# A change to a kernel

A Trainium2 kernel in raw Bass. Each change is traced through the code before it is run; then its result is given, and at the end why.

## The inputs

From the reference program:

~~~python
D_MODEL = 1024
BATCH = 1
SEQ = 128
DEPTH = 1
DEC_BATCH = 1
DEC_SEQ = 512
PAST_LEN = 128
GRID_W = 64
N_HEADS = 8
N_KV_HEADS = 2
GROUP = N_HEADS // N_KV_HEADS
HEAD_DIM = 64
ATTN_WIDTH = N_HEADS * HEAD_DIM
KV_WIDTH = N_KV_HEADS * HEAD_DIM
WINDOW = 128
BLOCK = 128
ROPE_THETA = 10000.0
AXIS_DIM = HEAD_DIM // 2
AXIS_FREQS = AXIS_DIM // 2
CONV_CH = D_MODEL - ATTN_WIDTH
CONV_K = 31
CONV_PAD = CONV_K // 2
IN_WIDTH = ATTN_WIDTH + 2 * KV_WIDTH + 2 * CONV_CH
MIX_WIDTH = ATTN_WIDTH + CONV_CH
N_KEYS = 128
N_EXPERTS = N_KEYS * N_KEYS
PEER_HEADS = 8
PEER_QDIM = 256
PEER_HALF = PEER_QDIM // 2
PEER_TOPK = 16
PEER_TOKEN_BLOCK = 128
EPS = 1e-6
kernel_name = "hybrid_dit_swa_conformer_peer_step"
_drawn_inputs = setup_inputs
def setup_inputs(seed: int = 0) -> dict:
    key = jax.random.key(seed)
    ks = jax.random.split(key, 24)
    f = jnp.float32
    n = lambda k, shape, s: jax.random.normal(k, shape, f) * s
    return {
        "x_prompt": n(ks[0], (BATCH, SEQ, D_MODEL), 1.0),
        "x_sample": n(ks[1], (DEC_BATCH, DEC_SEQ, D_MODEL), 1.0),
        "cache_k": n(ks[2], (DEC_BATCH, DEPTH, PAST_LEN, N_KV_HEADS, HEAD_DIM), 1.0),
        "cache_v": n(ks[3], (DEC_BATCH, DEPTH, PAST_LEN, N_KV_HEADS, HEAD_DIM), 1.0),
        "c": n(ks[4], (DEC_BATCH, D_MODEL), 1.0),
        "c_ctx": n(ks[5], (D_MODEL,), 1.0),
        "norm1": 1.0 + n(ks[6], (DEPTH, D_MODEL), 0.01),
        "norm2": 1.0 + n(ks[7], (DEPTH, D_MODEL), 0.01),
        "w_ada": n(ks[8], (DEPTH, D_MODEL, 6 * D_MODEL), 0.5 * D_MODEL ** -0.5),
        "b_ada": n(ks[9], (DEPTH, 6 * D_MODEL), 0.02),
        "w_in": n(ks[10], (DEPTH, D_MODEL, IN_WIDTH), D_MODEL ** -0.5),
        "w_out": n(ks[11], (DEPTH, MIX_WIDTH, D_MODEL), MIX_WIDTH ** -0.5),
        "q_norm": 1.0 + n(ks[12], (DEPTH, HEAD_DIM), 0.01),
        "k_norm": 1.0 + n(ks[13], (DEPTH, HEAD_DIM), 0.01),
        "attn_sink": n(ks[14], (DEPTH, N_HEADS), 0.5),
        "conv_dw": n(ks[15], (DEPTH, CONV_K, CONV_CH), CONV_K ** -0.5),
        "conv_dw_b": n(ks[16], (DEPTH, CONV_CH), 0.02),
        "conv_ln_g": 1.0 + n(ks[17], (DEPTH, CONV_CH), 0.01),
        "conv_ln_b": n(ks[18], (DEPTH, CONV_CH), 0.02),
        "conv_pw": n(ks[19], (DEPTH, CONV_CH, CONV_CH), CONV_CH ** -0.5),
        "peer_wq": n(ks[20], (DEPTH, D_MODEL, PEER_HEADS * PEER_QDIM), D_MODEL ** -0.5),
        "peer_keys": n(ks[21], (DEPTH, PEER_HEADS, 2, N_KEYS, PEER_HALF), PEER_HALF ** -0.5),
        "peer_u": n(ks[22], (DEPTH, N_EXPERTS, D_MODEL), D_MODEL ** -0.5),
        "peer_v": n(ks[23], (DEPTH, N_EXPERTS, D_MODEL), 1.0),
    }
def setup_inputs(seed=0):
    import zlib
    import numpy as np
    out = dict(_drawn_inputs(seed))
    spreads = {}
    factors = {'cache_k': 3.197,
     'cache_v': 11.356,
     'norm1': 5.718,
     'norm2': 11.131,
     'q_norm': 8.0,
     'k_norm': 5.518,
     'attn_sink': 8.0,
     'conv_dw_b': 4.348,
     'conv_ln_g': 36.58,
     'conv_ln_b': 17.754}
    for name, (base, spread) in spreads.items():
        noise = np.random.default_rng([zlib.crc32(name.encode()), seed]).standard_normal(out[name].shape)
        drawn = base * np.exp(spread * noise) if base else spread * noise
        out[name] = __import__('jax').numpy.asarray(drawn.astype(out[name].dtype))
    for name, factor in factors.items():
        out[name] = (out[name] * factor).astype(out[name].dtype)
    return out
~~~

## The kernel

This version passes the check below. Parts that the changes do not touch are left out, as marked.

~~~python
from contextlib import ExitStack
import concourse.bass as bass
from concourse import mybir
F32 = mybir.dt.float32
F32R = mybir.dt.float32r
BF16 = mybir.dt.bfloat16
U32 = mybir.dt.uint32
ACT = mybir.ActivationFunctionType
ALU = mybir.AluOpType
AX_X = mybir.AxisListType.X
P = 128
D = 1024
DC = D // P
T_L, T_P = 512, 128
N = T_L + T_P
TILES = N // P
# ... lines 17 to 19 left out
N_DENSE = TILES - N_GATHER
ND = N_DENSE * P
# ... lines 22 to 26 left out
NY = T_L + PAD + T_P
YP = T_L + PAD
# ... lines 29 to 38 left out
RING = 4
N_ADA1, N_IN, N_ADA2, N_PW, N_OUT, N_WQ, N_ADA3 = 16, 14, 24, 4, 8, 16, 8
S_ADA1, S_IN, S_PW, S_OUT, S_WQ, S_ADA3, S_END = 0, 16, 54, 58, 66, 82, 90
# ... lines 42 to 56 left out
M_SH1, M_SC1, M_G1, M_SH2, M_SC2, M_G2 = (8 * i for i in range(6))
# ... lines 58 to 65 left out
NG = ND // TG
QUAD = 4
def attention_units():
    units = []
    for t in (TP, *range(T_L // P)):
        if t == TP:
            spans, m0 = [(0, True, TP, 1)], 2
        elif t == 0:
            spans, m0 = [(0, True, 0, 2), (2, False, 0, 1)], 2
        elif t == T_L // P - 1:
# ... lines 76 to 83 left out
TAP_OPS = TAPS + 1
def build(nc, x_in, wblk, vecs, consts, kctx, vctx, keys, table, ublk, vtab, y_out, o_k, o_v):
    ctx = ExitStack()
    with ctx:
        def sb(name, shape, dt=F32):
            return ctx.enter_context(nc.sbuf_tensor(name, shape, dt))
        def sem(name):
            return ctx.enter_context(nc.semaphore(name))
        x = sb("x", [P, DC, N])
        vec = sb("vec", [P, V_END])
        con = sb("con", [P, C_END])
# ... lines 95 to 100 stand in the diff
        ef = sb("ef", [P, TILES, SLOTS])
        h2tok = sb("h2tok", [P, N_GATHER, D])
        bestf = sb("bestf", [P, TILES, 2, TOP])
        top = sb("top", [P, TILES, TOP])
        topi = sb("topi", [P, TILES, TOP], U32)
        topf = sb("topf", [P, TILES, TOP], BF16)
        den = sb("den", [P, TILES * PH])
        mx, nm, sd, rs, es, rd = (sb(n, [P, 3, 4]) for n in ("mx", "nm", "sd", "rs", "es", "rd"))
        ixr = sb("ixr", [P, 2, 8], U32)
        av, ge, cf = (sb(n, [P, GB]) for n in ("av", "ge", "cf"))
        eT = sb("eT", [P, ND], U32)
        e1T, e2T, gT = (sb(n, [P, ND]) for n in ("e1T", "e2T", "gT"))
        slab = sb("slab", [P, 38400])
        def view(c0, *shape):
            n = 1
            for k in shape:
                n *= k
            flat = slab[:, c0:c0 + n]
            names = "abcd"[:len(shape)]
            if len(shape) == 1:
                return flat
            return flat.rearrange(f"p ({' '.join(names)}) -> p {' '.join(names)}", **dict(zip(names, shape)))
        h = view(0, DC, N)
        ring = view(5120, RING, DC, P)
        keyT = view(9216, SB, P)
        lead = [view(5120 + 1024 * j, DC, P) for j in range(14)] + [view(21872 + 1024 * j, DC, P) for j in range(2)]
        z = view(11264, QK, N)
        GLW = PAD + T_L + PAD + T_P + PAD
        gl = view(14464, CC, GLW)
        y = view(17204, CC, NY)
        sm = (view(19824, 4, 512), view(21872, 4, 512), view(36352, 4, 512))
        diag = view(35328, 2, 4, P)
        pt = view(23920, 2, 4, 4, P)
        mix = view(28016, DC, N)
        vtok = view(33136, TILES, P)
        rb = view(33776, NY)
        rq = view(34432, N)
        kc = view(35072, P)
        vc = view(35200, P)
        zsq = view(28016, QK, N)
# ... lines 141 to 146 stand in the diff
        scr = view(25344, 2, TILES, P)
        hit = view(13824, TILES, CAND, TOP)
        place = view(22784, TILES * TOP * CAND // 2).bitcast(BF16).rearrange("p (t n k) -> p t n k", t=TILES, n=CAND)
        cand, cand2, eid = view(17824, TILES, CAND), view(18080, TILES, CAND), view(35456, TILES, CAND)
        hit_last = view(35712, N_GATHER, CAND, TOP)
        half, half_last = view(22784, TILES, TOP, CAND // 2), view(37312, N_GATHER, TOP, CAND // 2)
        ex = view(18608, TILES, PH, TOP)
        count = view(19248, CAND * TOP // 2).bitcast(BF16).rearrange("p (n k) -> p n k", n=CAND)
        accs = (view(9216, 2, D), view(23552, 2, D))
        e1u, e2u = (view(33792 + n, ND).bitcast(U32) for n in (0, ND))
        gnT, away = view(34560, ND), view(34944, 4, KEYS)
# ... lines 158 to 162 left out
        wgt = view(36864, 4, ND)
# ... lines 164 to 166 left out
        whi, uhi, vhi = split("whi", 0, [P, 2, ND]), split("uhi", 768, [P, 2, DC, P]), split("vhi", 3072, [P, 2, D])
        ulo, vlo, wlo = split("ulo", 5120, [P, 4, DC, P]), split("vlo", 19456, [P, 4, D]), split("wlo", 36864, [P, 4, ND])
        hhi, hlo = split("hhi", 27648, [P, DC, ND]), split("hlo", 30720, [P, DC, ND])
        g_dram = nc.dram_tensor("g_dram", [KEYS // QUAD, P, NG, QUAD * TG], F32).ap()
        psum = ctx.enter_context(nc.psum_tensor("psum", [P, 8, 512], F32))
        def bank(b, n=1):
            return psum[:, b:b + n, :].rearrange("p a n -> p (a n)")
        ld_vec = sem("ld_vec"); ld_x = sem("ld_x"); ld_con = sem("ld_con"); ld_sel = sem("ld_sel"); ld_key = sem("ld_key"); cond_zero = sem("cond_zero"); ones_set = sem("ones_set"); cond_set = sem("cond_set")
        mod_set = sem("mod_set"); row_copied = sem("row_copied"); ada_tp = sem("ada_tp"); blk_done = sem("blk_done")
        squares = sem("squares"); sums = sem("sums"); sums_read = sem("sums_read"); inverse = sem("inverse"); root = sem("root"); piled = sem("piled")
        scaled = sem("scaled"); h_ready = sem("h_ready"); lin_act = sem("lin_act"); lin_dve = sem("lin_dve"); spread = sem("spread")
        znorm = sem("znorm"); rd_set = sem("rd_set"); rot_done = sem("rot_done"); rot_read = sem("rot_read"); qk_ready = sem("qk_ready"); sc_done = sem("sc_done")
        sc_read = sem("sc_read"); mx_ready = sem("mx_ready"); ex_done = sem("ex_done"); p_ready = sem("p_ready"); tp_done = sem("tp_done")
# ... lines 180 to 186 stand in the diff
        g_made = sem("g_made"); g_first = sem("g_first"); g_laid = sem("g_laid"); hsplit = sem("hsplit"); uhi_set = sem("uhi_set"); ulo_set = sem("ulo_set")
        vhi_set = sem("vhi_set"); vlo_set = sem("vlo_set"); act_done = sem("act_done"); gel_set = sem("gel_set"); w_set = sem("w_set")
        whi_set = sem("whi_set"); wlo_set = sem("wlo_set"); out_done = sem("out_done"); row_used = sem("row_used")
        ix_copied = sem("ix_copied"); dots = sem("dots"); gelued = sem("gelued"); coef = sem("coef"); acc_set = sem("acc_set")
        summed = sem("summed"); evacuated = sem("evacuated"); fin_tp = sem("fin_tp"); fin_read = sem("fin_read"); stored = sem("stored")
        kv_stored = sem("kv_stored")
        lead_in = [sem(f"lead_in{i}") for i in range(N_ADA1)]
        ring_in = [sem(f"ring_in{i}") for i in range(RING)]
        u_in, v_in, g_in, g_out = ([sem(f"{n}{i}") for i in range(2)] for n in ("u_in", "v_in", "g_in", "g_out"))
        row_in = [sem(f"row_in{i}") for i in range(GR)]
        block = ctx.enter_context(nc.Block())
# ... lines 198 to 200 left out
        lin, stat = (bank(0, 2), bank(2, 2)), bank(4, 2)
# ... lines 202 to 211 left out
        def _(sp):
            def load(blk, n):
                def one(j, i=None):
                    at = blk + j
                    src = wblk[at] if i is None else wblk[bass.ds(i * RING + at, 1)].rearrange("a p c n -> (a p) c n")
                    sp.wait_ge(blk_done, at - RING + 1 if i is None else i * RING + (at - RING + 1))
                    sp.dma_start(ring[:, at % RING], src).then_inc(ring_in[at % RING], 16)
                whole = n // RING
                with sp.Fori(0, whole) as i:
                    for j in range(RING):
                        one(j, i)
                for j in range(whole * RING, n):
# ... lines 224 to 230 left out
            for j in range(RING):
                sp.wait_ge(blk_done, j + 1)
# ... lines 233 to 235 left out
            load(S_IN + RING, S_OUT - S_IN - RING)
# ... lines 237 to 245 left out
            def load_quad(q_, odd, last=False):
                sp.wait_ge(act_done, 4 * q_ - 2)
                u_pair(0, bass.ds(2 * q_, 1))
                sp.wait_ge(out_done, 4 * q_ - 2)
                v_pair(0, bass.ds(2 * q_, 1))
                sp.wait_ge(act_done, 4 * q_)
                u_pair(1, bass.ds(2 * q_ + 1, 1))
                if not last:
                    sp.wait_ge(w_set, 4 * q_)
                    weights_quad(1 - odd, bass.ds(q_ + 1, 1))
                sp.wait_ge(out_done, 4 * q_)
                v_pair(1, bass.ds(2 * q_ + 1, 1))
# ... lines 258 to 261 left out
            sp.wait_ge(blk_done, S_END)
# ... lines 263 to 267 left out
            sp.wait_ge(g_laid, ND // 4)
# ... lines 269 to 288 left out
        def _(pe):
            def weights(seq, i=None):
                if seq < N_ADA1:
                    pe.wait_ge(lead_in[seq], 16)
                    return lead[seq]
                n = 16 * ((seq - N_ADA1) // RING + 1)
                pe.wait_ge(ring_in[seq % RING], n if i is None else i * 16 + n)
                return ring[:, seq % RING]
            def ada(seq, b, j0=0, j1=ADA_G):
                for j in range(j0, j1):
                    w = weights(seq + j - j0)
# ... lines 300 to 302 left out
                    last.then_inc(blk_done, 1)
# ... lines 304 to 308 left out
            def both(dst, w, src, l0, p0, start, stop):
                pe.matmul(dst[:, 0:512], w, src[:, l0:l0 + T_L], start=start, stop=stop)
                return pe.matmul(dst[:, 512:N], w, src[:, p0:p0 + T_P], start=start, stop=stop)
            def column_sum(src, chunks, k):
                if k:
                    pe.wait_ge(sums_read, k)
                for c in range(chunks):
                    last = both(stat, ones[:], src[:, c, :], 0, T_L, c == 0, c == chunks - 1)
                last.then_inc(sums, 1)
            def linear(dst, w, src, chunks=DC, p0=T_L, fresh=None):
                for c in range(chunks):
                    if fresh is not None:
                        pe.wait_ge(h_ready, fresh + c + 1)
                    last = both(dst, w[:, c, :], src[:, c, :], 0, p0, c == 0, c == chunks - 1)
                last.then_inc(blk_done, 1)
# ... lines 324 to 327 left out
            for g in range(groups1):
                ada(S_ADA1 + ADA_G * g, g)
                if g == 0:
                    pe.wait_ge(squares, 1)
# ... lines 332 to 337 left out
            def spread_root(c):
                pe.wait_ge(sums_read, 2) if c < 1 else pe.wait_ge(znorm, c)
                both(stat, con[0:2 * QK, C_SPREAD + P * c:C_SPREAD + P * (c + 1)], rq[0:2 * QK, :], 0, T_L, True, True).then_inc(spread, 1)
            def rotate(c):
# ... lines 342 to 344 left out
                pe.matmul(psum[:, 6, :], con[:, C_ROT:C_ROT + P], z[:, c, 0:T_L], start=True, stop=True).then_inc(rot_done, 1)
            def root_sums():
                pe.wait_ge(ld_con, 48)
                pe.wait_ge(lin_act, B_QK + 1)
                pe.wait_ge(sums_read, 1)
                for c in range(QK):
                    last = both(stat[0:2 * QK], con[:, C_SUM + 10 * c:C_SUM + 10 * c + 10], zsq[:, c, :], 0, T_L, c == 0, c == QK - 1)
                last.then_inc(sums, 1)
            for b, (kind, _) in enumerate(IN_KINDS):
                if b >= 2:
                    pe.wait_ge(lin_act, b - 1)
                w = weights(in_block(b))
                if kind == "v":
                    for t in range(TILES):
                        for c in range(DC):
                            last = pe.matmul(lin[b % 2][:, t * P:(t + 1) * P], h[:, c, t * P:(t + 1) * P], w[:, c, :],
                                             start=(c == 0), stop=(c == DC - 1))
                    last.then_inc(blk_done, 1)
                elif b == B_LAST:
                    pe.wait_ge(root, 2)
                    spread_root(0)
                    pe.wait_ge(mod_set, N_MID)
                    for c in range(DC):
                        last = both(lin[b % 2], w[:, c, :], h[:, c, :], 0, T_L, c == 0, c == DC - 1)
                        if c == DC - 1:
                            last.then_inc(blk_done, 1)
# ... lines 371 to 373 left out
                else:
                    linear(lin[b % 2], w, h, fresh=None if b else 0)
# ... lines 376 to 427 left out
            def conv_sum(src):
                for c in range(CC):
                    pe.matmul(psum[:, 4, :], ones[:], src[:, c, 0:512], start=(c == 0), stop=(c == CC - 1))
                    last = pe.matmul(psum[:, 5, 0:NY - 512], ones[:], src[:, c, 512:NY], start=(c == 0), stop=(c == CC - 1))
                last.then_inc(sums, 1)
# ... lines 433 to 435 left out
            pe.wait_ge(lin_act, N_IN)
# ... lines 437 to 440 left out
            for un in range(N_UNITS):
# ... lines 442 to 448 left out
                if un == N_UNITS - 1:
                    pe.wait_ge(sums_read, 3)
                    pe.wait_ge(squares, 2)
# ... lines 452 to 456 left out
            pe.wait_ge(attn_ready, N_UNITS)
            for b in range(N_PW):
                if b >= 2:
                    pe.wait_ge(lin_act, N_IN + b - 1)
                linear(lin[b % 2], weights(S_PW + b), y, CC, YP)
            pe.wait_ge(lin_act, N_IN + N_PW)
            def out_blocks(i, first):
                for j in range(RING):
                    pe.wait_ge(lin_dve, max(j - 1, 0) + 1 if first else i * RING + j)
                    linear(lin[j % 2], weights(S_OUT + j, None if first else i), mix)
            pe.wait_ge(mod_set, 1 + N_MID)
# ... lines 468 to 478 stand in the diff
                if i is None:
                    if b >= 2:
                        pe.wait_ge(sk_read, b - 1)
                else:
                    pe.wait_ge(sk_read, i * RING + (b - 1))
                kt = keyT[:, b, :] if i is None else keyT[:, bass.ds(i * RING + b, 1), :].rearrange("p a n -> p (a n)")
                for k, t in enumerate(ORDER):
                    b0 = 4 + 2 * (b % 2) + k // 4
# ... lines 487 to 500 stand in the diff
            key_scores(SB - 1)
            for k in range(N_GATHER):
                t = ORDER[k]
                for half in range(2):
                    for c in range(4):
                        last = pe.transpose(psum[:, 2 * k + half, c * P:(c + 1) * P], h[:, 4 * half + c, t * P:(t + 1) * P], ident)
                    last.then_inc(h2_tp, 1)
            pe.wait_ge(sk_read, SB)
            for g in range(N_ADA3 // ADA_G):
                ada(S_ADA3 + ADA_G * g, 4 + g)
            pe.wait_ge(row_copied, groups1 + (N_ADA2 + N_ADA3) // ADA_G)
# ... lines 512 to 522 left out
            for b in range(ND // 4):
# ... lines 524 to 531 left out
                if b == ND // 8:
                    pe.wait_ge(slot_set, N_DENSE)
                    pe.wait_ge(hsplit, 2)
                    pe.wait_ge(ulo_set, 2)
                if b >= ND // 8:
                    n, c, k = early[b - ND // 8]
                    w, m = ((uhi[:, n], hhi), (uhi[:, n], hlo), (ulo[:, n], hhi))[k]
                    last = pe.matmul(psum[:, n, 0:ND], w[:, c, :], m[:, c, :], start=(c == 0 and k == 0), stop=(c == DC - 1 and k == 2))
                    if c == DC - 1 and k == 2:
                        last.then_inc(act_done, 1)
            def activations(n, jj):
# ... lines 543 to 547 left out
                for c in range(DC):
                    for w, m in ((uhi[:, b], hhi), (uhi[:, b], hlo), (ulo[:, jj % 4], hhi)):
                        last = pe.matmul(psum[:, b, 0:ND], w[:, c, :], m[:, c, :], start=(m_ == 0), stop=(m_ == 3 * DC - 1))
# ... lines 551 to 563 left out
            pe.wait_ge(g_laid, ND // 4)
# ... lines 565 to 586 left out
        def _(act):
            def add_shift(half, col):
                for c in range(DC):
                    act.wait_ge(scaled, DC * half + c + 1)
                    act.activation(h[:, c, 0:T_L], h[:, c, 0:T_L], ACT.Identity, bias=mod[:, col + c, 0:1])
                    act.activation(h[:, c, T_L:N], h[:, c, T_L:N], ACT.Identity, bias=mod[:, col + c, 1:2]).then_inc(h_ready, 1)
# ... lines 593 to 596 left out
            act.activation(h, x[:], ACT.Square).then_inc(squares, 1)
            def copy_rows(done, dst, b):
                act.wait_ge(blk_done, done)
                act.copy(dst, psum[:, b, :]).then_inc(row_copied, 1)
            groups1 = N_ADA1 // ADA_G
            for g in range(groups1):
                copy_rows(S_ADA1 + ADA_G * (g + 1), modrow[0][:, g], g)
                if g == groups1 - 2:
                    act.wait_ge(inverse, 1)
                    act.activation(rb[:, 0:N], rb[:, 0:N], ACT.Sqrt).then_inc(root, 1)
            add_shift(0, M_SH1)
            for b, (kind, c) in enumerate(IN_KINDS):
                act.wait_ge(blk_done, in_block(b) + 1)
                src = lin[b % 2][:, 0:N]
                if kind == "v":
                    act.copy(vtok.rearrange("p t n -> p (t n)"), src).then_inc(lin_act, 1)
                elif kind in "kq":
                    act.copy(z[:, c, :], src)
                    act.activation(zsq[:, c, :], src, ACT.Square).then_inc(lin_act, 1)
                else:
                    left, right, func = (ga, gap, ACT.Copy) if kind == "a" else (gg, ggp, ACT.Sigmoid)
                    act.activation(left[:, c, :], src[:, 0:T_L], func)
                    act.activation(right[:, c, :], src[:, T_L:N], func).then_inc(lin_act, 1)
# ... lines 620 to 622 left out
                elif b % 2 == 0 and g:
                    act.wait_ge(ada_tp, 1 + g)
                    for j in range(ADA_G):
                        col = M_G1 + ADA_G * (g - 1) + j
                        last = act.activation(mod[:, col, :], psum[:, 6 if g < N_MID else 7, 2 * j:2 * j + 2], ACT.Identity, bias=V(V_BADA + col))
                    last.then_inc(mod_set, 1)
                if b == B_QK:
                    act.wait_ge(inverse, 2)
                    act.activation(rq[0:2 * QK, :], rq[0:2 * QK, :], ACT.Sqrt).then_inc(root, 1)
            def exps(un):
                b, nk = un % 3, UNITS[un][4]
                act.wait_ge(mx_ready, un + 1)
                for j in range(4):
                    act.activation(sm[b][:, j, 0:nk * P], sm[b][:, j, 0:nk * P], ACT.Exp, bias=nm[:, b, j:j + 1], accum_out=rs[:, b, j:j + 1])
                act.activation(es[:, b, :], sd[:, b, :], ACT.Exp).then_inc(ex_done, 1)
            def lay(un):
# ... lines 639 to 641 left out
                for j in range(4):
                    k, at = 4 * un + j, 2 * (j % 2) + j // 2
                    act.wait_ge(tp_done, k + 1)
                    act.copy(pt[:, un % 2, 0:nk, at, :], psum[:, 2 * (k % 2), 0:nk * P].rearrange("p (k n) -> p k n", k=nk)).then_inc(tp_read, 1)
            def mixed(un):
                t, pair, _, _, _ = UNITS[un]
                act.wait_ge(pv_done, un + 1)
                act.copy(mix[:, 2 * pair:2 * pair + 2, t * P:(t + 1) * P],
                         psum[:, 1 + 2 * (un % 2), 0:2 * P].rearrange("p (h n) -> p h n", h=2)).then_inc(attn_ready, 1)
            exps(0)
            for un in range(N_UNITS):
                if un + 1 < N_UNITS:
                    exps(un + 1)
                else:
                    act.wait_ge(centred, CC)
                    act.activation(view(0, CC, NY), y, ACT.Square).then_inc(squares, 1)
# ... lines 658 to 660 left out
            act.wait_ge(inverse, 3)
            act.activation(rb, rb, ACT.Sqrt).then_inc(root, 1)
            mixed(N_UNITS - 1)
            for c in range(CC):
                act.wait_ge(yscaled, c + 1)
                act.activation(y[:, c, :], y[:, c, :], ACT.Silu, bias=V(V_LB + c), scale=V(V_LG + c)).then_inc(y_ready, 1)
            act.dma_start(o_k, z[:, 0, T_L:N]).then_inc(kv_stored, 16)
            act.dma_start(o_v, vtok[:, TP, :]).then_inc(kv_stored, 16)
            for b in range(N_PW):
                act.wait_ge(blk_done, S_PW + b + 1)
                act.copy(mix[:, QC + b, :], lin[b % 2][:, 0:N]).then_inc(lin_act, 1)
# ... lines 672 to 685 stand in the diff
                    act.copy(q[:, j, :], lin[j % 2][:, 0:N]).then_inc(lin_act, 1)
            queries(0, True)
            with act.Fori(1, N_WQ // RING) as i:
                queries(i, False)
            for k in range(N_GATHER):
                for half in range(2):
                    act.wait_ge(h2_tp, 2 * k + half + 1)
                    act.copy(h2tok[:, k, 512 * half:512 * (half + 1)], psum[:, 2 * k + half, :]).then_inc(h2_tok, 1)
            for g in range(N_ADA3 // ADA_G):
                copy_rows(S_ADA3 + ADA_G * (g + 1), modrow[2][:, g], 4 + g)
            def u_lead(n, jj, first=False):
                act.wait_ge(u_in[jj // 2 % 2], n * 4 - 4 * (jj % 4) + 16)
                if not (first and jj < 2):
                    act.wait_ge(act_done, n - 1)
                act.copy(uhi[:, jj % 2], uraw[:, jj // 2 % 2, jj % 2]).then_inc(uhi_set, 1)
            act.wait_ge(shifted, 1)
            act.activation(ex, ex, ACT.Exp).then_inc(exped, 1)
            act.wait_ge(hsplit, 2)
            for n in range(2):
                u_lead(n, n, True)
            for k in range(N_DENSE):
                t = ORDER[N_GATHER + k]
                act.wait_ge(by_slot, k + 1)
                act.copy(eT[:, t * P:(t + 1) * P], psum[:, k, 0:P]).then_inc(slot_number, 1)
                act.copy(gT[:, t * P:(t + 1) * P], psum[:, k, P:2 * P])
                act.activation(gnT[:, t * P:(t + 1) * P], psum[:, k, P:2 * P], ACT.Copy, scale=-1.0).then_inc(slot_set, 1)
            def distance(b):
# ... lines 713 to 715 left out
                act.activation(away[:, b % 4, :], con[:, C_IOTA:C_IOTA + KEYS], ACT.Abs, bias=e2T[:, col:col + 1], scale=-1.0).then_inc(away_set, 1)
            def hot_row(b):
# ... lines 718 to 721 left out
                act.activation(hot_b[:, b % 4, 3, :], away[:, b % 4, :], ACT.Relu, bias=gT[:, col:col + 1], scale=gnT[:, col:col + 1])\
# ... lines 723 to 728 left out
            for b in range(ND // 4):
                if b + 3 < ND // 4:
                    distance(b + 3)
                if b + 2 < ND // 4:
# ... lines 733 to 737 left out
                act.copy(gbuf[:, group % 2, :, 4 * m:4 * m + 4],
                         psum[:, 4 + b % 4, :].rearrange("p (t k) -> p k t", t=4)).then_inc(g_laid, 1)
            gwf = gw[:].rearrange("p t s -> p (t s)")
            def v_lead(n, jj, first=False):
                act.wait_ge(v_in[jj // 2 % 2], n * 4 - 4 * (jj % 4) + 16)
                if not (first and jj < 2):
                    act.wait_ge(out_done, n - 1)
                act.copy(vhi[:, jj % 2, :], vraw[:, jj // 2 % 2, jj % 2, :]).then_inc(vhi_set, 1)
            def gelu(n, jj):
                act.wait_ge(act_done, n + 1)
                act.activation(wgt[:, jj % 4, :], psum[:, jj % 2, 0:ND], ACT.Gelu).then_inc(gel_set, 1)
            def w_lead(n, jj):
                act.wait_ge(w_set, n + 1)
                act.copy(whi[:, jj % 2, :], wgt[:, jj % 4, :]).then_inc(whi_set, 1)
            def coefficients(n, jj, static=False):
                for e in range(2):
# ... lines 754 to 757 left out
                    g_col = slice(2 * n + e, 2 * n + e + 1) if static else bass.ds(2 * n + e, 1)
                    act.activation(cf[:, at:at + 1], gwf[:, g_col], ACT.Copy, scale=ge[:, at:at + 1]).then_inc(coef, 1)
# ... lines 760 to 784 left out
            for t in range(N_DENSE):
# ... lines 786 to 788 left out
                act.copy(final_src(k), bank(2 + 2 * ORDER[k], 2)).then_inc(evacuated, 1)
        @block.vector
        def _(v):
# ... lines 792 to 797 left out
            def read_mod(k, b, n, col):
                v.wait_ge(ada_tp, k)
                bias = V(V_BADA + col, n).unsqueeze(2).broadcast_to([P, n, 2])
                v.tensor_tensor(mod[:, col:col + n, :], psum[:, b, 0:2 * n].rearrange("p (c k) -> p c k", k=2), bias, ALU.add).then_inc(mod_set, 1)
                v.wait_ge(mod_set, k)
            def norm_gain(half, scale_col, norm_col):
                for k in range(2):
                    step(v.scalar_tensor_tensor(out=gain[:, half, k, :], in0=mod[:, scale_col:scale_col + DC, k], scalar=1.0,
                                                in1=V(norm_col, DC), op0=ALU.add, op1=ALU.mult))
                settle()
            def inverse_mean(k, r, src, width):
                v.wait_ge(sums, k)
                v.tensor_scalar(r, src, 1.0 / width, EPS, ALU.mult, ALU.add).then_inc(sums_read, 1)
                v.wait_ge(sums_read, k)
                v.reciprocal(r, r).then_inc(inverse, 1)
            def rms_scale(half, root_k):
                v.wait_ge(root, root_k)
                for c in range(DC):
                    v.scalar_tensor_tensor(out=h[:, c, 0:T_L], in0=x[:, c, 0:T_L], scalar=gain[:, half, 0, c:c + 1], in1=rb[:, 0:T_L],
                                           op0=ALU.mult, op1=ALU.mult)
                    v.scalar_tensor_tensor(out=h[:, c, T_L:N], in0=x[:, c, T_L:N], scalar=gain[:, half, 1, c:c + 1], in1=rb[:, T_L:N],
                                           op0=ALU.mult, op1=ALU.mult).then_inc(scaled, 1)
            def taps(c, k0, k1):
                for k in range(k0, k1):
                    src, dst = gl[:, c, k:k + NY], rb if k % 2 else y[:, c, :]
                    w = V(V_CW + TAPS * c + k)
                    if k == 0:
                        ins = v.tensor_scalar(dst, src, w, V(V_CB + c), ALU.mult, ALU.add)
                    elif k == 1:
                        v.wait_ge(conv_step, TAP_OPS * c)
                        ins = v.tensor_scalar(dst, src, w, None, ALU.mult)
                    else:
                        v.wait_ge(conv_step, TAP_OPS * c + k - 1)
                        ins = v.scalar_tensor_tensor(out=dst, in0=src, scalar=w, in1=dst, op0=ALU.mult, op1=ALU.add)
                    ins.then_inc(conv_step, 1)
                if k1 == TAPS:
                    v.wait_ge(conv_step, TAP_OPS * c + TAPS)
                    v.tensor_tensor(y[:, c, :], y[:, c, :], rb, ALU.add).then_inc(conv_step, 1)
            def gate(c, ready):
                v.wait_ge(lin_act, ready)
                step(v.tensor_tensor(gl[:, c, PAD:PAD + T_L], ga[:, c], gg[:, c], ALU.mult))
                step(v.tensor_tensor(gl[:, c, 2 * PAD + T_L:GLW - PAD], gap[:, c], ggp[:, c], ALU.mult))
                settle()
            v.sem_inc(lin_dve, 1)
            v.wait_ge(ld_vec, 16)
            v.wait_ge(ld_x, 16)
            inverse_mean(1, rb[:, 0:N], stat[:, 0:N], D)
# ... lines 845 to 848 left out
            step(v.memset(gl[:, :, PAD + T_L:2 * PAD + T_L], 0.0))
# ... lines 850 to 853 left out
            def unit_root(c):
                v.wait_ge(spread, c + 1)
                v.scalar_tensor_tensor(out=z[:, c, :], in0=z[:, c, :], scalar=V(V_QG if c else V_KG), in1=stat[:, 0:N],
                                       op0=ALU.mult, op1=ALU.mult).then_inc(znorm, 1)
            def place_turn(c):
# ... lines 859 to 861 left out
                step(v.tensor_tensor(rope[:, c % 2, 0, :], z[:, c, 0:T_L], con[:, C_COS:C_COS + T_L], ALU.mult))
                v.wait_ge(rot_done, c + 1)
                v.tensor_tensor(rope[:, c % 2, 1, :], psum[:, 6, :], con[:, C_SIN:C_SIN + T_L], ALU.mult).then_inc(rot_read, 1)
                settle()
                v.wait_ge(rot_read, c + 1)
                v.tensor_tensor(z[:, c, 0:T_L], rope[:, c % 2, 0, :], rope[:, c % 2, 1, :], ALU.add).then_inc(qk_ready, 1)
            inverse_mean(2, rq[0:2 * QK, :], stat[0:2 * QK, 0:N], HD)
# ... lines 869 to 874 left out
            def mask_and_max(un):
# ... lines 876 to 881 left out
                for j in range(4):
                    v.wait_ge(sc_done, 2 * un + j // 2 + 1)
                    v.tensor_tensor_reduce(out=sm[b][:, j, 0:w], in0=psum[:, 4 + j, 0:w], in1=con[:, C_MASK + m0 * P:C_MASK + m0 * P + w], scale=SCALE,
                                           scalar=sink[:, j:j + 1], op0=ALU.add, op1=ALU.max, accum_out=mx[:, b, j:j + 1]).then_inc(sc_read, 1)
                v.wait_ge(sc_read, 4 * un + 4)
                step(v.tensor_scalar(nm[:, b, :], mx[:, b, :], -1.0, None, ALU.mult))
                v.tensor_tensor(sd[:, b, :], sink, mx[:, b, :], ALU.subtract).then_inc(mx_ready, 1)
            def reciprocals(un):
# ... lines 890 to 897 left out
                v.tensor_tensor(diag[:, un % 2], ident.unsqueeze(1).broadcast_to([P, 4, P]), rd[:, b, :].unsqueeze(2).broadcast_to([P, 4, P]), ALU.mult)\
# ... lines 899 to 905 left out
            for un in range(N_UNITS):
# ... lines 907 to 910 left out
                if un == N_UNITS - 2:
                    v.wait_ge(sums, 3)
                    v.tensor_scalar(rb, stat[:, 0:NY], 1.0 / (CC * P), None, ALU.mult).then_inc(sums_read, 1)
                    v.wait_ge(sums_read, 3)
                    v.wait_ge(conv_step, CC * TAP_OPS)
                    for c in range(CC):
                        v.tensor_tensor(y[:, c, :], y[:, c, :], rb, ALU.subtract).then_inc(centred, 1)
                if un + 1 < N_UNITS:
                    reciprocals(un + 1)
            inverse_mean(4, rb, stat[:, 0:NY], CC * P)
            v.wait_ge(root, 3)
            v.wait_ge(centred, CC)
            for c in range(CC):
                v.tensor_tensor(y[:, c, :], y[:, c, :], rb, ALU.mult).then_inc(yscaled, 1)
            v.wait_ge(mod_set, 1 + N_MID)
            norm_gain(1, M_SC2, V_NORM2)
            for j in range(N_OUT):
                v.wait_ge(blk_done, S_OUT + j + 1)
                for k, (c0, c1) in enumerate(((0, T_L), (T_L, N))):
# ... lines 930 to 935 stand in the diff
                        v.wait_ge(piled, j - 2)
# ... lines 937 to 946 stand in the diff
                v.wait_ge(folded, i * TILES)
                v.tensor_reduce(ef[:, :, bass.ds((i - 1) * TOP, TOP)], half, AX_X, ALU.add).then_inc(looked, 1)
            def search(i, first):
                k = [0]
                def tk(ins):
                    k[0] += 1
                    return ins.then_inc(topk_step, 1)
                def own():
                    v.wait_ge(topk_step, i * HEAD_STEPS + (1 + k[0]))
                    hold()
                for s_ in range(2):
# ... lines 958 to 960 left out
                    if s_ == 0 and not first:
                        v.wait_ge(number_step, i * NUMBER_STEPS)
# ... lines 963 to 977 left out
                v.sem_inc(ranked, 1)
# ... lines 979 to 998 left out
                tk(v.tensor_tensor(ex[:, :, bass.ds(i, 1), :].rearrange("p t a k -> p t (a k)"), top[:],
                                   top[:, :, 0:1].broadcast_to([P, TILES, TOP]), ALU.subtract))
                own()
                if not first:
                    numbers(i)
                    v.wait_ge(valued, i * TILES)
# ... lines 1005 to 1016 left out
            def tried_numbers(k):
                t = N_GATHER + k
                v.tensor_tensor(hit[:, t], place[:, t], eid[:, t, :].unsqueeze(2).broadcast_to([P, CAND, TOP]), ALU.mult).then_inc(tried, 1)
# ... lines 1020 to 1023 left out
            def u_rest(n, jj):
                v.wait_ge(uhi_set, n + 1)
                v.tensor_tensor(ulo[:, jj % 4], uraw[:, jj // 2 % 2, jj % 2], uhi[:, jj % 2].bitcast(F32), ALU.subtract).then_inc(ulo_set, 1)
            exh = ex.rearrange("p t h k -> p (t h) k")
            v.wait_ge(found, PH)
            v.wait_ge(number_step, PH * NUMBER_STEPS)
# ... lines 1030 to 1038 left out
            v.tensor_tensor(gw[:].rearrange("p t (h k) -> p (t h) k", h=PH), exh, den[:].unsqueeze(2).broadcast_to([P, TILES * PH, TOP]), ALU.mult)\
# ... lines 1040 to 1044 left out
            for k in range(N_DENSE):
# ... lines 1046 to 1056 left out
                for b in range(k * P // 4, (k + 1) * P // 4):
                    if b >= 4:
                        v.wait_ge(g_made, b - 3)
                    for m in range(3):
                        col = token_of(b) + m
                        v.tensor_scalar(hot_b[:, b % 4, m, :], con[:, C_IOTA:C_IOTA + KEYS], e2T[:, col:col + 1], gT[:, col:col + 1],
                                        ALU.is_equal, ALU.mult)
# ... lines 1064 to 1067 left out
                if k == 0:
                    v.wait_ge(folded, TILES * (PH - 1) + N_GATHER)
# ... lines 1070 to 1078 left out
            def w_rest(n, jj):
                v.wait_ge(whi_set, n + 1)
                v.wait_ge(w_set, n + 1)
                v.tensor_tensor(wlo[:, jj % 4, :], wgt[:, jj % 4, :], whi[:, jj % 2, :].bitcast(F32), ALU.subtract).then_inc(wlo_set, 1)
            def v_rest(n, jj):
                v.wait_ge(vhi_set, n + 1)
                v.tensor_tensor(vlo[:, jj % 4, :], vraw[:, jj // 2 % 2, jj % 2, :], vhi[:, jj % 2, :].bitcast(F32), ALU.subtract).then_inc(vlo_set, 1)
            def weigh(n, jj):
# ... lines 1087 to 1090 left out
                v.tensor_tensor(wb, wb, gin[:, jj // QUAD, :, m * TG:(m + 1) * TG], ALU.mult).then_inc(w_set, 1)
            def dot(n, jj, k, e):
                sl = 2 * jj + e
                v.wait_ge(row_in[sl % GR], 8 * n - 8 * (jj % (GR // 2)) + 16)
                v.scalar_tensor_tensor(out=rows[:, sl % GR, 0:D], in0=rows[:, sl % GR, 0:D], scalar=1.0, in1=h2tok[:, k, :],
                                       op0=ALU.mult, op1=ALU.mult, accum_out=av[:, sl:sl + 1]).then_inc(dots, 1)
            def add_row(n, jj, k, e, first=False):
                sl = 2 * jj + e
                v.wait_ge(coef, 2 * n + (e + 1))
                if not first:
                    v.wait_ge(row_used, 2 * n + e)
                v.scalar_tensor_tensor(out=accs[k][:, e, :], in0=rows[:, sl % GR, D:2 * D], scalar=cf[:, sl:sl + 1], in1=accs[k][:, e, :],
                                       op0=ALU.mult, op1=ALU.add).then_inc(row_used, 1)
            def expert_step(i, k, first=False, last=False):
                for jj in range(JB):
                    n = i * JB + jj
                    v_rest(n, jj)
                    if not (last and jj == JB - 1 or first and jj == 0):
# ... lines 1109 to 1113 left out
                    for e in range(2):
                        add_row(n, jj, k, e, first and jj == 0 and e == 0)
# ... lines 1116 to 1126 left out
            for k in range(TILES):
                t = ORDER[k]
                for c in range(DC):
# ... lines 1130 to 1132 left out
                    v.scalar_tensor_tensor(out=xc, in0=psum[:, c // 4, (c % 4) * P:(c % 4 + 1) * P], scalar=mod[:, M_G2 + c, int(t == TP):int(t == TP) + 1],
                                           in1=xc, op0=ALU.mult, op1=ALU.add).then_inc(fin_read, 1)
        @block.gpsimd
        def _(pool):
            pool.memset(scond[:], 0.0).then_inc(cond_zero, 1)
            pool.memset(ones[:], 1.0).then_inc(ones_set, 1)
            def look_up(i, tiles, hit, half):
                pool.wait_ge(ranked, i + 1)
                pool.sem_inc(paced_pool, 1)
                pool.tensor_copy(bestf[:], besti).then_inc(number_step, 1)
                pool.wait_ge(number_step, i * NUMBER_STEPS + 1)
                pool.sem_inc(paced_pool, 1)
                pool.tensor_scalar(bestf[:, :, 0, :], bestf[:, :, 0, :], float(KEYS), None, ALU.mult).then_inc(number_step, 1)
                pool.wait_ge(number_step, i * NUMBER_STEPS + 2)
                at = 0
                for i0, rows_, w in RUNS:
                    shape = [P, TILES, rows_, w]
                    pool.tensor_tensor(eid[:, :, at:at + rows_ * w].rearrange("p h (r w) -> p h r w", r=rows_),
                                       bestf[:, :, 0, i0:i0 + rows_].unsqueeze(3).broadcast_to(shape),
                                       bestf[:, :, 1, 0:w].unsqueeze(2).broadcast_to(shape), ALU.add).then_inc(number_step, 1)
                    at += rows_ * w
                pool.wait_ge(number_step, (i + 1) * NUMBER_STEPS)
                pool.wait_ge(found, i + 1)
                for t in range(tiles):
# ... lines 1157 to 1162 stand in the diff
            idxf = idxu[:].rearrange("p t s -> p (t s)")
            def fetch_pair(n, jj, copies, static=False, wait=True):
                q_ = jj % JB
                half = q_ // 4
                if q_ % 4 == 0:
                    pool.tensor_copy(ixr[:, half, :], idxf[:, 2 * n:2 * n + 8] if static else idxf[:, bass.ds(2 * n, 8)]).then_inc(ix_copied, 1)
                    pool.wait_ge(ix_copied, copies)
                for e in range(2):
                    sl = 2 * q_ + e
                    if wait:
                        pool.wait_ge(row_used, 2 * n + (e + 1 - GR))
                    pool.sem_inc(paced_pool, 1)
                    pool.indirect_dma_start(out=rows[:, sl % GR, :], out_offset=None, in_=table,
                                            in_offset=bass.IndirectOffsetOnAxis(ap=ixr[:, half, sl % 8:sl % 8 + 1], axis=0)).then_inc(row_in[sl % GR], 16)
            pool.wait_ge(row_copied, (N_ADA1 + N_ADA2 + N_ADA3) // ADA_G)
            pool.wait_ge(ada_tp, 2 + N_MID)
            pool.wait_ge(hsplit, 2)
# ... lines 1180 to 1192 left out
            pool.wait_ge(g_made, ND // 4)
# ... lines 1194 to 1205 left out
def constants():
# ... lines 1207 to 1228 left out
    t = np.arange(T_L)
# ... lines 1230 to 1232 left out
    con[:, C_COS:C_COS + T_L] = np.cos(ang)
    con[:, C_SIN:C_SIN + T_L] = np.sin(ang)
    return con
def kernel(x_prompt, x_sample, cache_k, cache_v, c, c_ctx, norm1, norm2, w_ada, b_ada, w_in, w_out, q_norm, k_norm, attn_sink,
# ... lines 1237 to 1257 left out
    for b in range(N_IN):
# ... lines 1259 to 1302 left out
~~~

## The check

Each version is built for the chip and then run in the instruction-level simulator with its race detector on. The run must end, and the outputs must be finite and agree with the reference within bounds. A version can fail by a data race, a semaphore race, a deadlock, NaN or inf, wrong values, a read of memory that it has not written, or a refusal by the build. The simulator fills memory that was never written with NaN and refuses most reads of bytes that still belong to an earlier tile. The race detector takes semaphore waits and drains, with what follows from them, as order. Queue order serves between TensorE's matmuls and transposes, except in the row-tile case below; on another engine it does not order a compute instruction's write after an earlier compute instruction's read, whatever the distance. It also counts as data races, when nothing orders them, two engines on one PSUM bank and 32-partition quadrant, reads included; two matmuls from different row tiles of one tiling mode into one bank and quadrant; and two Pool instructions in which different Q7 cores both read or both write the same 16 partitions, the cores being counted from each operand's start partition. A wait on an engine's compute instruction covers its earlier compute instructions. Most reads of SBUF or PSUM bytes last written under another tensor's name are refused, padding included.

## Change 1, to the kernel above

~~~diff
--- before.py
+++ after.py
@@ -95,6 +95,7 @@
         ones = sb("ones", [P, P])
         mod = sb("mod", [P, 48, 2])
         gain = sb("gain", [P, 2, 2, DC])
+        qshift = sb("qshift", [P, 2, 2])
         scond = sb("scond", [P, DC, COLS])
         idxu = sb("idxu", [P, TILES, SLOTS], U32)
         gw = sb("gw", [P, TILES, SLOTS])
@@ -141,6 +142,7 @@
         ga, gg = view(19824, CC, 512), view(23920, CC, 512)
         gap, ggp = view(21872, CC, P), view(25968, CC, P)
         rope = view(28016, 2, 2, 512)
+        xg = view(13824, DC, N + 2)
         modrow = (view(19824, 4, ADA_G * P), view(22384, 2, ADA_G * P), view(9216, 2, ADA_G * P))
         q = view(11264, RING, N)
         best, besti = view(21504, TILES, 2, TOP), view(21664, TILES, 2, TOP).bitcast(U32)
@@ -180,7 +182,7 @@
         tp_read = sem("tp_read"); pv_done = sem("pv_done"); attn_ready = sem("attn_ready"); conv_step = sem("conv_step")
         centred = sem("centred"); yscaled = sem("yscaled"); y_ready = sem("y_ready"); sk_done = sem("sk_done"); sk_read = sem("sk_read")
         shifted = sem("shifted"); exped = sem("exped"); picked = sem("picked"); found = sem("found"); looked = sem("looked")
-        ranked = sem("ranked"); folded = sem("folded"); number_step = sem("number_step"); valued = sem("valued"); h2_tp = sem("h2_tp")
+        ranked = sem("ranked"); folded = sem("folded"); number_step = sem("number_step"); valued = sem("valued"); h2_tp = sem("h2_tp"); xg_ready = sem("xg_ready"); shift_laid = sem("shift_laid"); q_scaled = sem("q_scaled"); q_shift = sem("q_shift")
         h2_tok = sem("h2_tok"); dve_step = sem("dve_step"); topk_step = sem("topk_step"); paced = sem("paced")
         paced_pool = sem("paced_pool"); by_slot = sem("by_slot"); slot_number = sem("slot_number"); slot_set = sem("slot_set"); tried = sem("tried"); dense_looked = sem("dense_looked"); halves_set = sem("halves_set")
         hot_a_set = sem("hot_a_set"); hot_b_set = sem("hot_b_set"); hot_c_set = sem("hot_c_set"); away_set = sem("away_set")
@@ -468,11 +470,23 @@
             out_blocks(0, True)
             with pe.Fori(1, N_OUT // RING) as i:
                 out_blocks(i, False)
-            pe.wait_ge(piled, DC - 2)
-            both(stat, ones[:], h[:, 0, :], 0, T_L, True, False)
-            pe.wait_ge(squares, 2 + DC)
-            both(stat, ones[:], h[:, DC - 1, :], 0, T_L, False, True).then_inc(sums, 1)
-            pe.wait_ge(lin_dve, N_OUT + 1)
+            def early_queries(j):
+                pe.wait_ge(lin_dve, N_OUT + j)
+                w = weights(S_WQ + j)
+                for c in range(DC):
+                    if j == 0:
+                        pe.wait_ge(xg_ready, c + 1)
+                    pe.matmul(lin[j][:, 0:T_L], w[:, c, :], xg[:, c, 0:T_L], start=(c == 0), stop=(c == DC - 1))
+                    last = pe.matmul(lin[j][:, T_L:N + 2], w[:, c, :], xg[:, c, T_L:N + 2], start=(c == 0), stop=(c == DC - 1))
+                    if j == 0 and c == 3:
+                        pe.wait_ge(piled, DC - 2)
+                        both(stat, ones[:], h[:, 0, :], 0, T_L, True, False)
+                        pe.wait_ge(squares, 2 + DC)
+                        both(stat, ones[:], h[:, DC - 1, :], 0, T_L, False, True).then_inc(sums, 1)
+                last.then_inc(blk_done, 1)
+            pe.wait_ge(shift_laid, 1)
+            for j in range(2):
+                early_queries(j)
             def key_scores(b, i=None):
                 at = b % RING
                 pe.wait_ge(lin_act, N_IN + N_PW + b + 1 if i is None else i * RING + (N_IN + N_PW + b + 1))
@@ -487,14 +501,12 @@
                     last = pe.matmul(psum[:, b0, (k % 4) * P:(k % 4 + 1) * P], q[:, at, t * P:(t + 1) * P], kt, start=True, stop=True)
                 last.then_inc(sk_done, 1)
             def query_blocks(i, first):
-                for j in range(RING):
-                    pe.wait_ge(lin_act, N_IN + N_PW + max(j - 1, 0) if first else i * RING + (N_IN + N_PW + j - 1))
-                    linear(lin[j % 2], weights(S_WQ + j, None if first else i), h, fresh=DC if first and j == 0 else None)
-                    if first and j < 2:
-                        key_scores(j)
-                    elif not first or j > 2:
-                        key_scores(j - 1, None if first else i)
+                for j in range(2 if first else 0, RING):
+                    pe.wait_ge(lin_act, N_IN + N_PW + j - 1 if first else i * RING + (N_IN + N_PW + j - 1))
+                    linear(lin[j % 2], weights(S_WQ + j, None if first else i), h, fresh=DC if first and j == 2 else None)
+                    key_scores(j - 1, None if first else i)
             pe.wait_ge(ld_key, 16)
+            key_scores(0)
             query_blocks(0, True)
             with pe.Fori(1, N_WQ // RING) as i:
                 query_blocks(i, False)
@@ -672,14 +684,25 @@
             with act.Fori(0, N_OUT) as i:
                 act.wait_ge(lin_dve, i + 2)
                 act.activation(h[:, bass.ds(i, 1), :], x[:, bass.ds(i, 1), :], ACT.Square).then_inc(squares, 1)
+                act.activation(xg[:, bass.ds(i, 1), 0:T_L], x[:, bass.ds(i, 1), 0:T_L], ACT.Copy, scale=gain[:, 1, 0, bass.ds(i, 1)])
+                act.activation(xg[:, bass.ds(i, 1), T_L:N], x[:, bass.ds(i, 1), T_L:N], ACT.Copy, scale=gain[:, 1, 1, bass.ds(i, 1)]).then_inc(xg_ready, 1)
             act.wait_ge(inverse, 4)
             act.activation(rb[:, 0:N], rb[:, 0:N], ACT.Sqrt).then_inc(root, 1)
+            def finish_query(j):
+                act.wait_ge(blk_done, S_WQ + j + 1)
+                act.copy(qshift[:, j, :], lin[j][:, N:N + 2]).then_inc(q_shift, 1)
+                act.wait_ge(q_shift, j + 1)
+                act.wait_ge(q_scaled, j + 1)
+                act.activation(q[:, j, 0:T_L], q[:, j, 0:T_L], ACT.Identity, bias=qshift[:, j, 0:1])
+                act.activation(q[:, j, T_L:N], q[:, j, T_L:N], ACT.Identity, bias=qshift[:, j, 1:2]).then_inc(lin_act, 1)
+            act.wait_ge(kv_stored, 32)
+            finish_query(0)
             add_shift(1, M_SH2)
-            act.wait_ge(kv_stored, 32)
+            finish_query(1)
             act.wait_ge(h_ready, 2 * DC)
             act.copy(hhi[:], h[:, :, 0:ND]).then_inc(hsplit, 1)
             def queries(i, first):
-                for j in range(RING):
+                for j in range(2 if first else 0, RING):
                     act.wait_ge(blk_done, S_WQ + j + 1 if first else i * RING + (S_WQ + j + 1))
                     if not first:
                         act.wait_ge(sk_done, i * RING + (j + 1 - RING))
@@ -930,6 +953,8 @@
                     last = v.scalar_tensor_tensor(out=x[:, j, c0:c1], in0=lin[j % 2][:, c0:c1], scalar=mod[:, M_G1 + j, k:k + 1], in1=x[:, j, c0:c1],
                                                   op0=ALU.mult, op1=ALU.add)
                 last.then_inc(lin_dve, 1)
+                if j == 0:
+                    v.tensor_copy(xg[:, :, N:N + 2], mod[:, M_SH2:M_SH2 + DC, :]).then_inc(shift_laid, 1)
                 if j >= 2:
                     v.wait_ge(squares, 2 + j)
                     if j >= 3:
@@ -937,10 +962,13 @@
                     v.tensor_tensor(h[:, 0, :], h[:, 0, :], h[:, j - 1, :], ALU.add).then_inc(piled, 1)
             v.wait_ge(lin_dve, N_OUT + 1)
             inverse_mean(5, rb[:, 0:N], stat[:, 0:N], D)
+            def scale_query(j):
+                v.wait_ge(q_shift, j + 1)
+                v.tensor_tensor(q[:, j, :], lin[j][:, 0:N], rb[:, 0:N], ALU.mult).then_inc(q_scaled, 1)
+            v.wait_ge(root, 4)
+            scale_query(0)
             rms_scale(1, 4)
-            v.wait_ge(scaled, 2 * DC)
-            v.wait_ge(hsplit, 1)
-            v.tensor_tensor(hlo[:], h[:, :, 0:ND], hhi[:].bitcast(F32), ALU.subtract).then_inc(hsplit, 1)
+            scale_query(1)
             def hold():
                 v.sem_inc(paced, 1)
             def numbers(i):
@@ -1157,6 +1185,8 @@
                     pool.tensor_tensor(hit[:, t], place[:, t], eid[:, t, :].unsqueeze(2).broadcast_to([P, CAND, TOP]), ALU.mult).then_inc(valued, 1)
                     pool.wait_ge(valued, i * TILES + (t + 1))
                     pool.tensor_tensor(half[:, t].rearrange("p k n -> p n k"), hit[:, t, 0:CAND // 2], hit[:, t, CAND // 2:CAND], ALU.add).then_inc(folded, 1)
+            pool.wait_ge(hsplit, 1)
+            pool.tensor_tensor(hlo[:], h[:, :, 0:ND], hhi[:].bitcast(F32), ALU.subtract).then_inc(hsplit, 1)
             with pool.Fori(0, PH - 1) as i:
                 look_up(i, TILES, hit, half)
             look_up(PH - 1, N_GATHER, hit_last, half_last)
~~~

### Trace

1. The hunks, in order.
 - New SBUF tensor `qshift` [P,2,2].
 - New slab view `xg` at 13824, [P, 8, 642].
 - Four new semaphores: `xg_ready`, `shift_laid`, `q_scaled`, `q_shift`.
 - PE: `early_queries` runs query blocks 0 and 1 on `xg` into `lin[0]`, `lin[1]`, with the `stat` sum inside block 0.
 - PE: `query_blocks` starts at 2 on the first trip, and `key_scores(0)` goes in front of it.
 - ACT: two `xg` writes per trip, `finish_query(0)` and `finish_query(1)` around `add_shift(1, ...)`, `kv_stored` wait moved, `queries` from 2.
 - DVE: copy of the shift into `xg[:, :, N:N+2]`.
 - DVE: `scale_query(0)` and `scale_query(1)` around `rms_scale`; the `hlo` subtraction and its two waits go.
 - Pool: the `hlo` subtraction.

2. Space. `qshift` needs 16 bytes per partition. `xg` adds nothing to the slab and ends at 13824 + 5136 = 18960. The other lines of the total are not all printed.

3. What lies under `xg`, 13824 to 18960? `q` ends at 11264 + 4·640 = 13824, so it does not overlap. `z` chunk 4 (13824–14464), `gl` (14464 + 4·685 = 17204) and the front of `y` (17204 onward) do. The last PE readers are attention and the `S_PW` blocks on `y`. ACT writes `xg` trip i after `lin_dve >= i + 2`. The first DVE increment of that loop comes after `v.wait_ge(blk_done, S_OUT + 1)`, which PE reaches after the `S_PW` blocks. `gl` is read by the taps, closed by `v.wait_ge(conv_step, CC * TAP_OPS)`. The DVE copy follows the same `blk_done` wait. Clean.

4. Who overwrites `xg`? `hit` (13824–17824) by Pool after `ranked`, and `cand` (17824), `cand2` and `ex` by DVE in `search`, before any later buffer. These need key scores, which PE issues after both early blocks; `key_scores` waits on `lin_act` increments that need `blk_done`. So the reads are finished.

5. Inputs of the `xg` writes. `gain[:, 1, ...]` comes from `norm_gain(1, ...)`, ended by `settle()`, before any loop increment. `x[:, i]` is ready at `lin_dve = i + 2`: trip 0 at 2, trip 7 at 9. `mod[:, M_SH2...]` is columns 24 to 31; DVE stands after `mod_set, 1 + N_MID`, which also covers columns 32 to 39 used by `norm_gain`. A per-partition `scale` with `ACT.Copy` already occurs for `cf`, and the Trainium skill allows scale as a pointer operand.

6. PSUM in `early_queries`. `lin_dve` starts at 1 through `v.sem_inc`. Block j=0 waits 8, that is after DVE has done out block 6, the last user of banks 0–1. Block j=1 waits 9, after out block 7 in banks 2–3. The output columns 512 to 642 are 130 floats of the second bank, inside it. The `stat` matmuls in the middle go to banks 4–5, so their start flag, which by the Trainium skill's PSUM page clears bits over its own bank only, leaves the open group in 0–1 alone.

7. Can the middle waits hang? At c=3 PE needs `xg_ready` 4, then `piled` 6 and `squares` 10. DVE piles for j=2 to 7, six times; at j=7 it waits `squares` 9. ACT gives squares in trip order, gated only by `lin_dve`, which needs `S_OUT` blocks already issued. ACT then waits `inverse` 4, from DVE after `sums` 5. The increments of `inverse` are for k = 1, 2, 4, 5, four in all. No cycle.

8. The first query. ACT waits `kv_stored` 32 and `blk_done` S_WQ+1, copies `lin[0][:, 640:642]` from bank 1 and increments `q_shift`. DVE waits `q_shift` 1 before it reads banks 0–1 and writes `q[:, 0]`, so the two engines are not in bank 1 together. The `o_k` source in `z[:, 0]` lies under `q`; the DVE write comes after ACT's `kv_stored` wait through `q_shift`. ACT adds the bias after `q_scaled` 1. PE is in banks 2–3 meanwhile.

9. The second query. DVE order is scale 0, `rms_scale`, scale 1; ACT order is finish 0, `add_shift`, finish 1. `add_shift` needs `scaled`, which DVE gives before it waits `q_shift` 2; ACT then copies from bank 3 and gives 2. Neither blocks the other. `h` is overwritten by `rms_scale` only after `sums` 5, which covers PE's reads of `h[:, 0]` and `h[:, 7]`, and ACT's squares through `squares` 10.

10. PE afterwards. `key_scores(0)` waits `lin_act` base+1 and writes banks 4–5; DVE's read of `stat` came before `scale_query(0)`, which that increment covers. Block j=2 into `lin[0]` waits base+1; `fresh=DC` waits `h_ready` 9 to 16. `key_scores(1)` waits base+2. Block j=3 waits base+2 for `lin[1]`; `key_scores(2)` waits base+3 from ACT's `queries` j=2. At i=1, j=0 the score index is 3. The sequence 0, 1, 2, 3 is whole, and `blk_done` still counts one per block for the ring.

11. Does `hlo` on Pool touch something still read? With ND = 384, `hlo` covers 30720–33792. That overlaps `mix`, `vtok` and the first 16 columns of `rb` (33776 on). `scale_query(1)` reads `rb` on DVE, and the old same-engine wait on `scaled` is gone. Pool waits `hsplit` 1, which ACT gives after `finish_query(1)`, hence after `q_scaled` 2. That DVE increment covers every `rb` read. `vtok[:, TP]` is closed by `kv_stored` 32 on ACT, before that increment; `mix` by `blk_done`.

12. After `hlo`: ACT writes `uhi` over `h` after `hsplit` 2, and PE reads `hlo` after 2. Pool is the sole source of the second count and waits for the first, so no other increment can satisfy it. The subtraction is elementwise in SBUF from partition 0, so each Q7 core stays in its own 16 partitions. The destination is a `split` view whose definition is left out; the operation and dtypes are those DVE used. Whether Pool differs in writing that view is not shown.

13. The waits removed from DVE, `scaled` 16 and `hsplit` 1: `search` reads scores made after `lin_act`, so it is ordered behind ACT and PE by that path. It writes neither `rb` nor `q`.

14. Values. The result is rstd·Wᵀ(x·gain) + Wᵀshift, with column 0 for the latent part and 1 for the prompt, the same split as `add_shift`. This equals the old query apart from fp32 rounding; a near tie in the top-k could change a choice, though only between almost equal scores.

15. Weighing. No fault came out. The riskiest new access is Pool's `hlo` write over `rb[:, 0:16]`, closed by `act.wait_ge(q_scaled, j + 1)` in `finish_query(1)` before the `hsplit` increment. What remains open is Pool's output dtype and rounding in top-k. The forecast is a pass.

Verdict before the run: it passes the check (chance of passing: 80 in 100).

### Result

The version passed the check. It also gave the right result on a Trainium2 chip.

## Why change 1 passed

A near version failed with a data race:

~~~text
RaceCondition: Single-core race (core 0)
WRITE(slab) without proper synchronization with prior op READ(slab) that updates kv_stored to 16, but this WRITE only waited on kv_stored >= 0. The prior op is SDMA packets on HWDGE queue of Activation (qActDynamicHW) engines 0,1,2,3,4,5,6,7,8,9,10,11,12,13,14,15 (#0 on engine 0).
Prior Instruction I-3985 : ACT DMACopy out=[dt.float32@o_k_set:[[128, 128], [1, 128]]] in=[dt.float32@slab_set+11776:[[38400, 128], [1, 128]]] queue=qActDynamicHW mode=Copy oob_is_err=True cce_op=AluOpType.bypass single_packet=False ant_dge_precooked=True  update:S[kv_stored]+=16
[cut]
~~~

From that version to this one:

~~~diff
--- before.py
+++ after.py
@@ -696,8 +696,8 @@
                 act.activation(q[:, j, 0:T_L], q[:, j, 0:T_L], ACT.Identity, bias=qshift[:, j, 0:1])
                 act.activation(q[:, j, T_L:N], q[:, j, T_L:N], ACT.Identity, bias=qshift[:, j, 1:2]).then_inc(lin_act, 1)
+            act.wait_ge(kv_stored, 32)
             finish_query(0)
             add_shift(1, M_SH2)
             finish_query(1)
-            act.wait_ge(kv_stored, 32)
             act.wait_ge(h_ready, 2 * DC)
             act.copy(hhi[:], h[:, :, 0:ND]).then_inc(hsplit, 1)
~~~

The easiest place to break was `q` laid over `z`. `q = view(11264, RING, N)` starts where `z` starts, and the store `act.dma_start(o_k, z[:, 0, T_L:N])` reads slab columns 11776 to 11904. The new `scale_query(0)` on DVE writes `q[:, 0]`, columns 11264 to 11904, and waits on `q_shift`, not on `kv_stored`.

In the passing version `act.wait_ge(kv_stored, 32)` stands before `finish_query(0)`. ACT therefore raises `q_shift` only after both stores have landed, and DVE's `v.wait_ge(q_shift, j + 1)` inherits that order.

The near version differs only in that wait, which stood after `finish_query(1)`. There `q_shift` could rise while the DMA was still reading. The message names that read, `slab_set+11776` with 128 columns, and a WRITE that had waited on `kv_stored >= 0`. The part shown does not name the writer; it is likely DVE's `tensor_tensor` into `q[:, 0, :]`.

The rule comes from the message and the Trainium skill's DMA page: a DMA is finished only when its full completion count has arrived.

Pool's `hlo` write over `vtok[:, TP, :]` sits behind the same wait in both versions, because it follows `hsplit`.

The trace in hindsight. The forecast was right. Step 8 decided it: it put the `o_k` source in `z[:, 0]` under `q` and closed the DVE write through `q_shift` behind `kv_stored` 32, which is the order the near version lacked. The recount agrees on 13824 to 18960 for `xg`, four `inverse` increments, `squares` 9 and 10, score index 3 at i=1, j=0, and 33792 as the end of `hlo`. Step 15 ranked `hlo` over `rb` as riskiest; the near run broke at the access of step 8.

Step 13 on what `search` writes, step 12 on the `split` view and part of step 5 on `mod_set` rested on left-out lines. The pass and the chip run settle the doubts about Pool's output view and top-k rounding for the inputs checked.

To carry over. When a change lets another engine write first into a buffer laid over the source of a DMA store, check that the semaphore this writer waits on is raised only after the store's full completion count.
